# A change to a kernel

A Trainium2 kernel in raw Bass. Each change is traced through the code before it is run; then its result is given, and at the end why.

## The inputs

From the reference program:

~~~python
D_MODEL = 1024
BATCH = 1
SEQ = 128
DEPTH = 2
DEC_BATCH = 1
DEC_SEQ = 256
PAST_LEN = 128
GRID_W = 64
EPS = 1e-6
NEG_BIG = -1e30
ATTN_QBLK = 128
A_HEADS = 4
A_DIM = 32
ROPE_BASE = 10000.0
B_HEADS = 4
B_DK = 64
B_DV = 64
B_CHUNK = 32
C_HEADS = 4
C_DIM = 64
NA_WIN_H = 8
NA_WIN_W = 16
NA_QW = 16
NA_KW = NA_QW + NA_WIN_W
D_GROUPS = 4
D_GROUP_DIM = 64
A_W = A_HEADS * 2 * A_DIM
B_KW = B_HEADS * B_DK
B_VW = B_HEADS * B_DV
C_W = C_HEADS * C_DIM
D_W = D_GROUPS * D_GROUP_DIM
MIX_W = A_W + B_VW + C_W + D_W
PROJ_SPLITS = (A_W, A_W, A_W, B_KW, B_KW, B_KW, B_VW, B_VW, C_W, C_W, C_W, D_W)
PROJ_W = 3 * A_W + 3 * B_KW + 2 * B_VW + 3 * C_W + D_W
N_EXPERTS = 16
N_GROUPS = 4
TOP_K = 2
D_EXPERT = 512
kernel_name = "hybrid_dit_prefix_step"
_drawn_inputs = setup_inputs
def setup_inputs(seed: int = 0) -> dict:
    key = jax.random.key(seed)
    ks = jax.random.split(key, 26)
    f32 = jnp.float32
    nrm = lambda k, shape, s: jax.random.normal(k, shape, f32) * s
    return {
        "x_prompt": nrm(ks[0], (BATCH, SEQ, D_MODEL), 1.0),
        "x_sample": nrm(ks[1], (DEC_BATCH, DEC_SEQ, D_MODEL), 1.0),
        "cache_diff_k": nrm(ks[2], (DEC_BATCH, DEPTH, A_HEADS, PAST_LEN, 2 * A_DIM), 1.0),
        "cache_diff_v": nrm(ks[3], (DEC_BATCH, DEPTH, A_HEADS, PAST_LEN, 2 * A_DIM), 1.0),
        "cache_na_k": nrm(ks[4], (DEC_BATCH, DEPTH, C_HEADS, PAST_LEN, C_DIM), 1.0),
        "cache_na_v": nrm(ks[5], (DEC_BATCH, DEPTH, C_HEADS, PAST_LEN, C_DIM), 1.0),
        "state_hgrn": nrm(ks[6], (DEC_BATCH, DEPTH, 2, B_HEADS, B_DK, B_DV), 0.5),
        "c": nrm(ks[7], (DEC_BATCH, D_MODEL), 1.0),
        "c_ctx": nrm(ks[8], (D_MODEL,), 1.0),
        "norm1_g": 1.0 + nrm(ks[9], (DEPTH, D_MODEL), 0.05),
        "norm2_g": 1.0 + nrm(ks[10], (DEPTH, D_MODEL), 0.05),
        "ada_w": nrm(ks[11], (DEPTH, D_MODEL, 6 * D_MODEL), 0.5 * D_MODEL ** -0.5),
        "ada_b": nrm(ks[12], (DEPTH, 6 * D_MODEL), 0.02),
        "w_in": nrm(ks[13], (DEPTH, D_MODEL, PROJ_W), D_MODEL ** -0.5),
        "w_out": nrm(ks[14], (DEPTH, MIX_W, D_MODEL), MIX_W ** -0.5),
        "diff_lambda": nrm(ks[15], (DEPTH, 4, A_DIM), 0.1),
        "diff_subln_g": 1.0 + nrm(ks[16], (DEPTH, 2 * A_DIM), 0.05),
        "hgrn_lb_logits": nrm(ks[17], (DEPTH, 2, B_KW), 0.5),
        "hgrn_norm_g": 1.0 + nrm(ks[18], (DEPTH, B_DV), 0.05),
        "na_rpb": nrm(ks[19], (DEPTH, C_HEADS, 2 * NA_WIN_H - 1, 2 * NA_WIN_W - 1), 0.5),
        "router_w": nrm(ks[20], (D_MODEL, N_EXPERTS), D_MODEL ** -0.5),
        "router_b": nrm(ks[21], (N_EXPERTS,), 0.01),
        "moe_w_gate": nrm(ks[22], (DEPTH, N_EXPERTS, D_MODEL, D_EXPERT), D_MODEL ** -0.5),
        "moe_w_up": nrm(ks[23], (DEPTH, N_EXPERTS, D_MODEL, D_EXPERT), D_MODEL ** -0.5),
        "moe_w_down": nrm(ks[24], (DEPTH, N_EXPERTS, D_EXPERT, D_MODEL), D_EXPERT ** -0.5),
        "final_norm_g": 1.0 + nrm(ks[25], (D_MODEL,), 0.05),
    }
def setup_inputs(seed=0):
    import zlib
    import numpy as np
    out = dict(_drawn_inputs(seed))
    spreads = {}
    factors = {'state_hgrn': 8.0, 'hgrn_norm_g': 4.049}
    for name, (base, spread) in spreads.items():
        noise = np.random.default_rng([zlib.crc32(name.encode()), seed]).standard_normal(out[name].shape)
        drawn = base * np.exp(spread * noise) if base else spread * noise
        out[name] = __import__('jax').numpy.asarray(drawn.astype(out[name].dtype))
    for name, factor in factors.items():
        out[name] = (out[name] * factor).astype(out[name].dtype)
    return out
~~~

## The kernel

This version passes the check below. Parts that the changes do not touch are left out, as marked.

~~~python
import math
from contextlib import ExitStack
import numpy as np
import concourse.bass as bass
from concourse import mybir
F32 = mybir.dt.float32
U32 = mybir.dt.uint32
ALU = mybir.AluOpType
ACT = mybir.ActivationFunctionType
AX = mybir.AxisListType.X
P = 128
D = 1024
KC = D // P
L = 2
NT = 3
T = NT * P
H = 4
HP = 2
GRID_W = 64
EPS = 1e-6
NE = 16
FE = 512
FC = FE // P
BANKS = 8
SLOTS = 4
BLK = 4096
LEVELS = [64, 32, 16, 8, 4, 2, 1]
NLEV = len(LEVELS)
GRAM = 2 * NLEV + 1
DCOLS = 2 * NLEV * P + 4 * P + 2
TINY = 2.0 ** -60
RPB_H, RPB_W = 15, 31
RPER = 2 * GRID_W - 1
ADA_FIRST = [0, 1, 2, 3]
# ... lines 35 to 42 stand in the diff
BETWEEN = [[(l, j) for j in ADA_REST] for l in range(L)]
AHEAD = [[(l + 1, j) for j in ADA_FIRST if l + 1 < L] for l in range(L)]
PRE = [[("ada", 0, j) for j in ADA_FIRST if l == 0] + [("win", l, j) for j in WIN_ORDER[:-1]]
# ... lines 46 to 48 left out
BLOCK_NO = {blk: FIRST_BLOCK[l] + n for l in range(L) for n, blk in enumerate(PRE[l])}
MOD_ORDER = [(0, j) for j in ADA_FIRST] + [blk for l in range(L) for blk in BETWEEN[l] + AHEAD[l]]
MOD_BANK = 7
assert all(j % 4 == n % 4 for n, (_, j) in enumerate(MOD_ORDER))
assert all(len(p) % SLOTS == 0 for p in PRE) and 3 * NE % SLOTS == 0 and 3 * EXP_PER_BODY % SLOTS == 0
# ... lines 54 to 67 left out
def filler(l, at):
    kind, i = at
# ... lines 70 to 111 left out
        for job in layer_jobs(l):
# ... lines 113 to 116 left out
        for b, kind in enumerate(EJOBS):
# ... lines 118 to 120 left out
def hybrid_step(nc, x_prompt, x_sample, cache_diff_k, cache_diff_v, cache_na_k, cache_na_v, state_hgrn, ada_w, ada_b,
# ... lines 122 to 125 left out
    with ExitStack() as ctx:
        def sb(name, shape, dt=F32):
            return ctx.enter_context(nc.sbuf_tensor(name, shape, dt))
        def sem(name):
            return ctx.enter_context(nc.semaphore(name))
        ring = sb("ring", [P, SLOTS, BLK])
# ... lines 132 to 134 left out
        big = sb("big", [P, 7168])
        dbuf = sb("dbuf", [P, 2 * DCOLS])
# ... lines 137 to 153 left out
        lst = sb("lst", [P, NE, 4], U32)
        lsto = sb("lsto", [P, 4], U32)
        pay = sb("pay", [P, NT, 2, 4], U32)
        slotu = sb("slotu", [P, NT, 2], U32)
        ovt = sb("ovt", [1, 1 + 2 * MAXOV], mybir.dt.int32)
        rtmp = sb("rtmp", [P, 512])
        small = sb("small", [P, 290])
        ps = ctx.enter_context(nc.psum_tensor("ps", [P, BANKS, 512], F32))
        def carve(buf, at, *shape):
            names = "abcde"[:len(shape)]
            v = buf[:, at:at + int(np.prod(shape))]
            if len(shape) == 1:
                return v
            return v.rearrange(f"p ({' '.join(names)}) -> p {' '.join(names)}", **dict(zip(names, shape)))
        def strided(v, offset, *dims):
            return bass.AP(v.tensor, v.offset + offset, [list(v.ap[0])] + [list(d) for d in dims])
        tok = carve(big, 0, NT, PTOK)
        cqT = carve(big, NT * PTOK, HP, T)
        ckT = carve(big, NT * PTOK + HP * T, HP, 4 * P)
        xn = carve(big, 0, NT, D)
        htok = carve(big, 0, NT, D)
# ... lines 175 to 183 stand in the diff
            return v.rearrange("p (q a k) -> p q k a", q=4, k=KC)
        yr = carve(big, 0, NT, 2, D)
        junk = carve(big, 2 * NT * D, D)
# ... lines 187 to 193 left out
        Z = carve(dbuf, 0, 2, HP, T)
        E = carve(dbuf, 2 * HP * T, 2, HP, T)
        F = carve(dbuf, 4 * HP * T, 2, HP, T)
        dec = [dbuf[:, u * DCOLS:(u + 1) * DCOLS] for u in range(2)]
        prob = carve(dbuf, 0, 2, 2, T)
        wmix = carve(dbuf, 4 * T, 2, T)
        scb = carve(dbuf, 6 * T, 2, T)
        wT = carve(dbuf, 8 * T, 2, T)
# ... lines 202 to 212 stand in the diff
        nkout = carve(rtmp, 0, H, 64)
        stout = carve(gate[:, 1, :], 0, HP, 2, 64)
        o = [0]
# ... lines 216 to 219 left out
        ident = cst(P)
# ... lines 221 to 265 left out
        cnt, novv, pin, pexc, ex2 = (rtr(NE) for _ in range(5))
# ... lines 267 to 272 left out
        full = [sem(f"bank{b}_filled") for b in range(BANKS)]
        free = [sem(f"bank{b}_read_out") for b in range(BANKS)]
        landed = [sem(f"slot{s}_landed") for s in range(SLOTS)]
        d_x, d_const, d_par, d_row, d_out = (sem(n) for n in ("x_landed", "consts_landed", "params_landed", "rows_landed", "outputs_stored"))
        d_st, d_y = sem("scan_states_stored"), sem("y_stored")
        d_tabs = sem("masks_and_records_landed")
        d_skew = sem("skew_rows_written")
        d_tab, d_hrow, d_slot, d_lst = (sem(n) for n in ("table_cleared", "hidden_rows_stored", "slots_scattered", "slot_lists_landed"))
        d_yr = [sem(f"expert_rows_landed{t}") for t in range(NT)]
        d_g = [sem(f"gathered{i}") for i in range(2)]
        d_sc = [sem(f"expert_rows_stored{i}") for i in range(2)]
        s_sel, s_pay, s_ovt = (sem(n) for n in ("choices_ready", "slots_ready", "overflow_table_ready"))
        sync_passed, pool_passed = sem("sync_passed"), sem("pool_passed")
        ov = [{k: sem(f"ov{l}_{k}") for k in ("weights_landed", "tensor", "vector", "scalar", "list_landed", "gathered", "stored")} for l in range(L)]
        table = nc.dram_tensor("slot_table", (NE * T, 4), U32, kind="Internal").ap()
        hrow = nc.dram_tensor("hidden_rows", (T, D), F32, kind="Internal").ap()
        yrow = nc.dram_tensor("expert_rows", (2 * T, D), F32, kind="Internal").ap()
        skew = nc.dram_tensor("skew_rows", (L * H * RPB_H, GRID_W, RPER), F32, kind="Internal").ap()
        d_cache, d_state, d_bias, d_fin = (sem(n) for n in ("cache_landed", "state_landed", "bias_landed", "final_gain_landed"))
        ch_dve, ch_act, ch_pool = (sem(n) for n in ("vector_step", "scalar_step", "pool_step"))
        s_expc, s_sc, s_lbl, s_lbe = (sem(n) for n in ("exp_c_ready", "silu_c_ready", "init_exponents_ready", "init_exps_ready"))
        s_ss, s_ms, s_ln, s_xn = (sem(n) for n in ("sumsq_ready", "meansq_ready", "rstd_guess_ready", "xnorm_ready"))
        s_mod, s_e, s_f, s_lf = (sem(n) for n in ("modulation_ready", "exp_z_ready", "forget_ready", "log_forget_ready"))
        s_q, s_diff, s_dec, s_X, s_att = (sem(n) for n in ("q_ready", "exponents_ready", "decays_ready", "operands_ready", "b_scores_ready"))
        s_rope, s_bias, s_mx, s_pr, s_w = (sem(n) for n in ("rope_done", "bias_masked", "neg_max_ready", "c_latent_probs_ready", "weights_ready"))
        s_pss, s_pln, s_post = (sem(n) for n in ("sub_meansq_ready", "sub_rstd_guess_ready", "subnorm_ready"))
        s_rows = sem("modulation_blocks_read")
        s_diag, s_sq, s_rstd = sem("gate_diagonals_ready"), sem("head_squares_ready"), sem("head_rstd_ready")
        s_x, s_rl, s_re, s_y = (sem(n) for n in ("residual_done", "logits_ready", "router_exp_ready", "result_ready"))
        def bank(job, i=0):
            b, nth = place[job]
            return b, nth + i
        def begin(pe, job, i=0):
            b, nth = bank(job, i)
            if place[job][1] > 1:
                pe.wait_ge(free[b], nth - 1)
            return ps[:, b, :]
        def ready(eng, job, i=0):
            b, nth = bank(job, i)
            eng.wait_ge(full[b], nth)
            return ps[:, b, :]
        def moved(eng, job, i=0):
            b, nth = bank(job, i)
            eng.wait_ge(free[b], nth)
        def release(eng, ins, job, i=0):
            b, nth = bank(job, i)
            ins.then_inc(free[b], 1)
            eng.wait_ge(free[b], nth)
# ... lines 321 to 325 left out
                last_job[("wout", l, j)] = ("wo", l, j, NT - 1)
        def block_read(sp, blk):
            if blk[0] == "ada":
# ... lines 329 to 335 stand in the diff
            for n, m in enumerate(LEVELS):
                M, nb = 2 * m, P // (2 * m)
                ref = strided(c2, m, [129, 2], [M, nb], [0, m])
# ... lines 339 to 341 left out
            at = NLEV * 2 * P
            step(eng.tensor_copy(out[:, at:at + P], c2[:, 1:129]))
            step(eng.tensor_copy(out[:, at + 3 * P:at + 4 * P], c2[:, 129:257]))
            step(eng.tensor_scalar(out[:, at + P:at + 2 * P], c2[:, 129:257], -1.0, c2[:, 257:258], ALU.mult, ALU.add))
            step(eng.tensor_scalar(out[:, at + 2 * P:at + 3 * P], c2[:, 1:129], -1.0, c2[:, 128:129], ALU.mult, ALU.add))
            eng.tensor_copy(out[:, at + 4 * P:at + 4 * P + 2], strided(c2, 128, [129, 2])).then_inc(s_diff, 1)
            eng.wait_ge(s_diff, l * len(UNITS) + u + 1)
        def gate_of(e):
            at = slice(e, e + 1) if isinstance(e, int) else bass.ds(e, 1)
            return lst[:, at, 2].bitcast(F32)
        def stored(eng, l, i, c):
            n = 16 * (NE // 2 * l + c // 2)
            if isinstance(i, int):
                if n + 16 * (EXP_PER_BODY // 2) * i > 0:
                    eng.wait_ge(d_sc[c % 2], n + 16 * (EXP_PER_BODY // 2) * i)
            else:
                eng.wait_ge(d_sc[c % 2], i * (16 * (EXP_PER_BODY // 2)) + n)
        block = ctx.enter_context(nc.Block())
        @block.sync
        def _(sp):
            sp.dma_start(par[:, :], params).then_inc(d_par, 16)
            for l in range(L):
                for i_n, (kind, m, j) in enumerate(PRE[l]):
                    n = FIRST_BLOCK[l] + i_n
# ... lines 366 to 373 stand in the diff
                    if kind == "ada":
                        g, b = j // 4, j % 4
                        sp.dma_start(ring[:, n % SLOTS, :].rearrange("p (k n) -> p k n", k=2),
                                     ada_w[m, 2 * P * b:2 * P * (b + 1), 2048 * g:2048 * (g + 1)].rearrange("(k p) n -> p k n", p=P)
                                     ).then_inc(landed[n % SLOTS], 16)
                        continue
                    src = (w_in if kind == "win" else w_out)[l, :, j * 512:(j + 1) * 512]
                    sp.dma_start(ring[:, n % SLOTS, :].rearrange("p (k n) -> p k n", k=KC),
                                 src.rearrange("(k p) n -> p k n", p=P)).then_inc(landed[n % SLOTS], 16)
# ... lines 383 to 405 stand in the diff
                n_ov = sp.value_load(ovt[0:1, 0:1], min_val=0, max_val=MAXOV)
                with sp.If(n_ov > 0):
                    with sp.Fori(0, n_ov) as r:
                        e = sp.value_load(ovt[0:1, bass.ds(r + 1, 1)], min_val=0, max_val=NE - 1)
                        for q, view in enumerate((gview, uview, dview)):
                            dst = ring[:, q, :].rearrange("p (k n) -> p k n", k=(KC, KC, FC)[q])
                            sp.dma_start(dst, view[e]).then_inc(o_["weights_landed"], 16)
                        sp.wait_ge(o_["tensor"], 4 * r + 4)
                        sp.sem_inc(sync_passed, 1)
            sp.wait_ge(s_y, 1)
            sp.dma_start(y_prompt[0], xn[:, 0, :]).then_inc(d_y, 16)
            sp.dma_start(y_sample[0].rearrange("(t p) d -> p t d", p=P), xn[:, 1:3, :]).then_inc(d_y, 16)
            sp.wait_ge(d_y, 32)
            sp.wait_ge(d_out, 16 * 4 * L)
        @block.gpsimd
        def _(pool):
            n_pool = [0]
            def step(ins):
                n_pool[0] += 1
                ins.then_inc(ch_pool, 1)
                pool.wait_ge(ch_pool, n_pool[0])
# ... lines 427 to 432 left out
            pool.wait_ge(landed[SLOTS - 1], 16)
            pool.dma_start(mk[:, :, :], masks.rearrange("p (g n) -> p g n", g=GRAM)).then_inc(d_tabs, 16)
            pool.dma_start(pay[:, :, :, :], slots0[:, 4 * NE * NT:].rearrange("p (t k w) -> p t k w", t=NT, k=2)).then_inc(d_tabs, 16)
            for l in range(L):
                if l:
                    moved(pool, ("ao", l - 1, len(ATT) - 1))
                for n, src in enumerate((cache_diff_k, cache_diff_v, cache_na_k, cache_na_v)):
                    pool.dma_start(cachek[:, n, :, :], src[0, l].rearrange("h p d -> p h d")).then_inc(d_cache, 16)
# ... lines 441 to 472 left out
                for h in range(H):
                    for qt in range(2):
                        for r2 in range(2):
                            at = ((l * H + h) * RPB_H + 7 - 2 * qt - r2) * GRID_W * RPER + GRID_W - 1
                            src = bass.AP(skew.tensor, skew.offset + at, [[RPER - 1, GRID_W], [GRID_W * RPER, 4], [1, GRID_W]])
                            pool.dma_start(bias[64 * r2:64 * r2 + 64, h, qt, :, :], src).then_inc(d_bias, 16)
# ... lines 479 to 512 left out
                pool.dma_start(table.rearrange("(p r) w -> p (r w)", p=P), slots0[:, 0:4 * NE * NT]).then_inc(d_tab, 16)
                pool.wait_ge(d_tab, 16 * (l + 1))
                pool.wait_ge(s_pay, l + 1)
                for t in range(NT):
                    for k in range(2):
# ... lines 518 to 528 stand in the diff
                    if e + 2 < NE:
                        ready(pool, ("xt1", l), e)
                        gather(e + 2)
# ... lines 532 to 538 stand in the diff
                n_ov = pool.value_load(ovt[0:1, 0:1], min_val=0, max_val=MAXOV)
                with pool.If(n_ov > 0):
# ... lines 541 to 554 stand in the diff
                for b in range(2):
                    pool.wait_ge(d_sc[b], 16 * (NE // 2) * (l + 1))
                for t in range(NT):
                    pool.dma_start(yr[:, t, :, :], yrow[2 * t * P:2 * (t + 1) * P].rearrange("(p k) d -> p k d", k=2)).then_inc(d_yr[t], 16)
# ... lines 559 to 561 left out
        @block.scalar
        def _(act):
            n_act = [0]
            def step(ins):
                n_act[0] += 1
                ins.then_inc(ch_act, 1)
                act.wait_ge(ch_act, n_act[0])
            def rstd_guess(a, b, s_in, n_in, s_done):
                act.wait_ge(s_in, n_in)
                step(act.activation(lnv[:, a:b], ms[:, a:b], ACT.Ln))
                act.activation(rs[:, a:b], lnv[:, a:b], ACT.Exp, scale=-0.5).then_inc(s_done, 1)
# ... lines 573 to 589 left out
            def rows_out(q, rows=rows):
                if q:
                    ready(act, ("mod", q - 1))
                act.wait_ge(s_rows, 4 * (q + 1))
                act.activation(rows, ps[:, MOD_BANK, :], ACT.Copy).then_inc(free[MOD_BANK], 1)
# ... lines 595 to 610 left out
            act.wait_ge(d_par, 16)
            act.activation(e1, par_c, ACT.Exp, scale=-1.0).then_inc(s_expc, 1)
            for l in range(L):
# ... lines 614 to 624 left out
                act.activation(E, Z, ACT.Exp, scale=-1.0).then_inc(s_e, 1)
# ... lines 626 to 687 left out
                for t in range(NT):
                    for h2 in range(2):
                        copy_out(oB[:, t * H + h2:(t + 1) * H:2, :], ("bo", l, t, h2),
                                 src=lambda p: p[:, 0:P].rearrange("p (a b) -> p a b", a=HP))
# ... lines 692 to 695 left out
                for i in range(len(ATT) + 3):
                    if i < len(ATT):
# ... lines 698 to 705 left out
                        else:
                            scale = 32 ** -0.5 if m == "A" else 64 ** -0.5
# ... lines 708 to 715 left out
                    if i >= 3:
# ... lines 717 to 719 left out
                        dst = (oA if m == "A" else oC)[:, t * H + h, :]
# ... lines 721 to 735 left out
                for t in range(NT):
                    copy_out(hidden_half(t, 1), ("hb", l, t, 1), src=by_row)
                for t in range(NT):
                    moved(act, ("hb", l, t, 0))
                act.dma_start(hrow.rearrange("(t p) d -> p t d", p=P), htok).then_inc(d_hrow, 16)
                act.wait_ge(s_rl, l + 1)
                act.activation(score, logit, ACT.Exp, scale=-1.0).then_inc(s_re, 1)
# ... lines 743 to 777 stand in the diff
            n_dve = [0]
            def step(ins):
                n_dve[0] += 1
                ins.then_inc(ch_dve, 1)
                dve.wait_ge(ch_dve, n_dve[0])
# ... lines 783 to 788 left out
            def normalize(n):
                dve.wait_ge(s_ss, n + 1)
                dve.tensor_scalar(ms[:, 0:NT], ss[:, 0:NT], 1.0 / D, EPS, ALU.mult, ALU.add).then_inc(s_ms, 1)
# ... lines 792 to 832 left out
            def operands(l, u):
# ... lines 834 to 842 left out
                at = NLEV * 2 * P
# ... lines 844 to 846 left out
                kk = strided(d_, at + 2 * P, [P, 2], [1, P])
                step(dve.tensor_tensor(kk, kk, strided(k0, 0, [HP * T, 2], [1, P]), ALU.mult))
                step(dve.tensor_copy(gdec[:, u, :], d_[:, at + 4 * P:at + 4 * P + 2]))
                dve.tensor_tensor(d_[:, at:at + P], k0, kT[:, 1, hp, t * P:(t + 1) * P], ALU.add).then_inc(s_X, 1)
# ... lines 851 to 883 left out
            dve.wait_ge(d_par, 16)
            dve.tensor_tensor(scp[:, :, 0:2], par_c, e1, ALU.mult).then_inc(s_sc, 1)
            dve.wait_ge(d_const, 16)
            for l in range(L):
# ... lines 888 to 952 left out
                for i in range(len(ATT) + 3):
                    if i < len(ATT):
# ... lines 955 to 968 left out
                        else:
                            nm = 2 if m == "A" else 1
                            scale = 32 ** -0.5 if m == "A" else 64 ** -0.5
# ... lines 972 to 974 left out
                            dve.tensor_scalar(nmx[:, i % 2, 0:nm], mx[:, i % 2, 0:nm], -scale, None, ALU.mult).then_inc(s_mx, 1)
# ... lines 976 to 1074 left out
                dve.tensor_copy(slotu[:, :, :], slotf).then_inc(s_pay, 1)
                if AHEAD[l]:
                    modulation(group(*AHEAD[l][-1]))
# ... lines 1078 to 1083 stand in the diff
                def over_experts(v):
                    return v.unsqueeze(1).broadcast_to([P, MAXOV, NE])
                step(dve.tensor_tensor(mat, over_experts(pexc), rb, ALU.is_le))
                step(dve.tensor_tensor(mat2, over_experts(pin), rb, ALU.is_gt))
# ... lines 1088 to 1091 left out
                step(dve.tensor_scalar(mat2, mat2, float(CAP), float(CAP), ALU.mult, ALU.add))
# ... lines 1093 to 1095 left out
                step(dve.tensor_copy(ovt[0:1, 0:1], pin[0:1, NE - 1:NE]))
                step(dve.tensor_copy(ovt[0:1, 1:1 + MAXOV], oeid[0:1, :]))
                dve.tensor_copy(ovt[0:1, 1 + MAXOV:1 + 2 * MAXOV], orow[0:1, :]).then_inc(s_ovt, 1)
# ... lines 1099 to 1123 stand in the diff
                    with dve.Fori(0, n_ov) as r:
                        def sub(ins, n):
# ... lines 1126 to 1139 stand in the diff
                for t in range(NT):
                    dve.wait_ge(d_yr[t], 16 * (l + 1))
                    y = yr[:, t, 0, :]
# ... lines 1143 to 1148 left out
            dve.tensor_tensor(xn, xn, gate[:, 0, :].unsqueeze(1).broadcast_to([P, NT, D]), ALU.mult).then_inc(s_y, 1)
        @block.tensor
        def _(pe):
            def slot(l, kind, j):
                n = BLOCK_NO[(kind, l, j)]
                pe.wait_ge(landed[n % SLOTS], 16 * (n // SLOTS + 1))
                return ring[:, n % SLOTS, :].rearrange("p (k n) -> p k n", k=KC)
            def fill(ins, job, i=0):
                ins.then_inc(full[bank(job, i)[0]], 1)
            def matmuls(out, pairs):
                for n, (a, b) in enumerate(pairs):
                    ins = pe.matmul(out, a, b, start=(n == 0), stop=(n == len(pairs) - 1))
                return ins
            def mod_rows(l, j):
# ... lines 1163 to 1170 left out
                ins.then_inc(s_rows, 1)
# ... lines 1172 to 1202 left out
            for l in range(L):
# ... lines 1204 to 1215 left out
                def b_products(u):
                    t, hp = UNITS[u]
                    d_, at = dec[u % 2], NLEV * 2 * P
# ... lines 1219 to 1224 left out
                    def grams(g):
                        halves = [(("gram", l, u, h2, g), slice(64 * h2, 64 * h2 + 64)) for h2 in range(2)]
                        banks = [begin(pe, job) for job, _ in halves]
                        for k in range(4 * g, min(4 * g + 4, GRAM)):
                            last = []
# ... lines 1230 to 1319 left out
                for hp in range(HP):
                    kc = cachek[:, 0, 2 * hp:2 * hp + 2, :].rearrange("p a b -> p (a b)")
# ... lines 1322 to 1329 left out
                for i in range(len(ATT) + 3):
# ... lines 1331 to 1344 left out
                            kw = {"tile_position": (r.start, 0)} if m == "A" else {}
                            fill(pe.matmul(p[:, 0:nk], q[r, hp, t * P:(t + 1) * P], k[r, hp, keys], start=True, stop=True, **kw), job)
                    if 0 <= i - 2 < len(ATT):
                        m, t, h = ATT[i - 2]
                        pe.wait_ge(s_w, l * len(ATT) + i - 1)
                        src = wmix[:, i % 2, :] if m == "A" else prob[:, i % 2, 0, :]
# ... lines 1351 to 1366 left out
                for c in range(6):
                    src = (oA, oB, oC)[c // 2].rearrange("p (t h) c -> p t (h c)", t=NT)
# ... lines 1369 to 1393 left out
                fill(ins, job)
# ... lines 1395 to 1397 left out
                p = begin(pe, job)
                pe.wait_ge(s_sel, l + 1)
                for t in range(NT):
                    matmuls(p[:, t * NE:(t + 1) * NE], [(ones, selm[:, b, :]) for b in range(t)] + [(tri, selm[:, t, :])])
                fill(matmuls(p[:, NT * NE:(NT + 1) * NE], [(ones, selm[:, b, :]) for b in range(NT)]), job)
# ... lines 1403 to 1449 stand in the diff
                with pe.If(n_ov > 0):
                    for b, kind in enumerate(EJOBS):
                        moved(pe, (kind, l), NE - 1)
# ... lines 1453 to 1473 stand in the diff
    def dft(n):
        ang = 2 * np.pi * (np.outer(np.arange(n), np.arange(n)) % n) / n
        return np.cos(ang), np.sin(ang)
# ... lines 1477 to 1491 left out
    kc = np.arange(GRID_W)
# ... lines 1493 to 1544 left out
~~~

## The check

Each version is built for the chip and then run in the instruction-level simulator with its race detector on. The run must end, and the outputs must be finite and agree with the reference within bounds. A version can fail by a data race, a semaphore race, a deadlock, NaN or inf, wrong values, a read of memory that it has not written, or a refusal by the build. The simulator fills memory that was never written with NaN and refuses most reads of bytes that still belong to an earlier tile. The race detector takes semaphore waits and drains, with what follows from them, as order. Queue order serves between TensorE's matmuls and transposes, except in the row-tile case below; on another engine it does not order a compute instruction's write after an earlier compute instruction's read, whatever the distance. It also counts as data races, when nothing orders them, two engines on one PSUM bank and 32-partition quadrant, reads included; two matmuls from different row tiles of one tiling mode into one bank and quadrant; and two Pool instructions in which different Q7 cores both read or both write the same 16 partitions, the cores being counted from each operand's start partition. A wait on an engine's compute instruction covers its earlier compute instructions. Most reads of SBUF or PSUM bytes last written under another tensor's name are refused, padding included.

## Change 1, to the kernel above

~~~diff
--- before.py
+++ after.py
@@ -35,8 +35,9 @@
 ADA_REST = list(range(4, 12))
 WIN_ORDER = [2, 1, 3, 0, 4, 5]
 EXP_PER_BODY = 4
-CAP = P
-MAXOV = 5
+CAP = 96
+MAXOV = 7
+QT = 32
 NOWHERE = 1 << 20
 EJOBS = ["xt0", "xt1", "zt", "a", "dn0", "dn1", "u"]
 NBODY = NE // EXP_PER_BODY
@@ -175,9 +176,8 @@
         ybuf = carve(big, NT * D, 2, D)
         sS = carve(big, NT * D + 2 * D, FE)
         zb = carve(big, NT * D + 2 * D + FE, FE)
-        zb_by_f = zb.rearrange("p (c q) -> p q c", c=FC)
-        def by_f(v):
-            return v.rearrange("p (q c) -> p q c", c=FC)
+        zb_by_f = zb.rearrange("p (q c) -> p c q", c=FC)
+        sU = carve(big, NT * D + 2 * D + 2 * FE, FE)
         def hidden_half(t, b):
             return htok[:, t, :].rearrange("p (k q a) -> p q k a", k=KC, q=KC)[:, 4 * b:4 * b + 4]
         def by_row(v):
@@ -202,11 +202,11 @@
         oB = carve(dbuf, 10 * T, NT * H, 64)
         squares = carve(mprod[:, :, :].rearrange("p a b -> p (a b)"), 0, NT * H, 64)
         xg = carve(dbuf, 0, 2, D)
-        hTg = carve(dbuf, 2 * D, KC, P)
-        zTg = carve(dbuf, 2 * D + KC * P, FC, P)
+        hTg = carve(dbuf, 2 * D, 2, KC, CAP)
+        zTg = carve(dbuf, 2 * D + 2 * KC * CAP, FC, CAP)
         mflat = mprod[:, :, :].rearrange("p a b -> p (a b)")
         diag = carve(mflat, 0, 2, 4, P)
-        rows2 = carve(dbuf, 2 * D + KC * P + FC * P, 512)
+        rows2 = carve(dbuf, 2 * D + 2 * KC * CAP + FC * CAP, 512)
         rows = gate[:, 0, 0:512]
         lamt = carve(mflat, 0, L, 4, 32)
         Ud = carve(hT[:, :, :].rearrange("p a b -> p (a b)"), 0, 2, 768)
@@ -329,7 +329,15 @@
                 sp.wait_ge(s_rows, MOD_ORDER.index(blk[1:]) + 1)
             else:
                 ready(sp, last_job[blk])
-        EXPERT_LAST = ["a", "u", "dn1"]
+        def queued(q):
+            if q < 2:
+                return ("a", "u")[q], 0
+            if q == 3 * NE - 1:
+                return "dn1", NE - 1
+            e, kind = divmod(q + 1, 3)
+            return ("a", "u", "dn1")[kind], e - (kind == 2)
+        def queue_place(kind, e):
+            return next(q for q in range(3 * NE) if queued(q) == (kind, e))
         def exponents(eng, step, l, u):
             t, hp = UNITS[u]
             c2, out = C2[:, hp, t, :], dec[u % 2]
@@ -366,8 +374,8 @@
                     if i_n >= SLOTS:
                         block_read(sp, PRE[l][i_n - SLOTS])
                     elif n >= SLOTS:
-                        q = 3 * NE - SLOTS + i_n
-                        ready(sp, (EXPERT_LAST[q % 3], l - 1), q // 3)
+                        kind_, e_ = queued(3 * NE - SLOTS + i_n)
+                        ready(sp, (kind_, l - 1), e_)
                     if l and i_n == 1:
                         for t in range(NT):
                             sp.wait_ge(d_yr[t], 16 * l)
@@ -383,23 +391,16 @@
                 gview = moe_w_gate[l].rearrange("e (p k) n -> e p k n", p=P)
                 uview = moe_w_up[l].rearrange("e (p k) n -> e p k n", p=P)
                 dview = moe_w_down[l].rearrange("e (p k) n -> e p k n", p=P)
-                def expert_block(e, i, q, first):
+                for q in range(3 * NE):
                     slot = (len(PRE[l]) + q) % SLOTS
-                    if first and q < SLOTS:
+                    if q < SLOTS:
                         block_read(sp, PRE[l][len(PRE[l]) - SLOTS + q])
                     else:
-                        back = q - SLOTS
-                        ready(sp, (EXPERT_LAST[back % 3], l), i * EXP_PER_BODY + back // 3)
-                        if not first:
-                            sp.wait_ge(d_par, 16)
-                    src = (gview, uview, dview)[q % 3][e]
-                    dst = ring[:, slot, :].rearrange("p (k n) -> p k n", k=(KC, KC, FC)[q % 3])
-                    sp.dma_start(dst, src).then_inc(landed[slot], 16)
-                for q in range(3 * EXP_PER_BODY):
-                    expert_block(q // 3, 0, q, True)
-                with sp.Fori(1, NBODY) as i:
-                    for q in range(3 * EXP_PER_BODY):
-                        expert_block(i * EXP_PER_BODY + q // 3, i, q, False)
+                        kind_, e_ = queued(q - SLOTS)
+                        ready(sp, (kind_, l), e_)
+                    kind_, e_ = queued(q)
+                    src, kc = {"a": (gview, KC), "u": (uview, KC), "dn1": (dview, FC)}[kind_]
+                    sp.dma_start(ring[:, slot, :].rearrange("p (k n) -> p k n", k=kc), src[e_]).then_inc(landed[slot], 16)
                 o_ = ov[l]
                 ready(sp, ("dn1", l), NE - 1)
                 sp.wait_ge(s_ovt, l + 1)
@@ -518,11 +519,11 @@
                         pool.indirect_dma_start(table, bass.IndirectOffsetOnAxis(slotu[:, t, k:k + 1], 0), pay[:, t, k, :],
                                                 None).then_inc(d_slot, 16)
                 pool.wait_ge(d_slot, 16 * 2 * NT * (l + 1))
-                pool.dma_start(lst[:, :, :], table.rearrange("(e s) w -> s e w", e=NE)[0:CAP]).then_inc(d_lst, 16)
+                pool.dma_start(lst[0:CAP, :, :], table.rearrange("(e s) w -> s e w", e=NE)[0:CAP]).then_inc(d_lst, 16)
                 pool.wait_ge(d_lst, 16 * (l + 1))
                 pool.wait_ge(d_hrow, 16 * (l + 1))
                 def gather(e):
-                    pool.indirect_dma_start(xg[:, e % 2, :], None, hrow, bass.IndirectOffsetOnAxis(lst[:, e, 0:1], 0)).then_inc(d_g[e % 2], 16)
+                    pool.indirect_dma_start(xg[0:CAP, e % 2, :], None, hrow, bass.IndirectOffsetOnAxis(lst[0:CAP, e, 0:1], 0)).then_inc(d_g[e % 2], 16)
                 gather(0)
                 gather(1)
                 for e in range(NE + 1):
@@ -532,7 +533,7 @@
                     if e:
                         moved(pool, ("dn0", l), e - 1)
                         moved(pool, ("dn1", l), e - 1)
-                        pool.indirect_dma_start(yrow, bass.IndirectOffsetOnAxis(lst[:, e - 1, 1:2], 0), ybuf[:, (e - 1) % 2, :], None,
+                        pool.indirect_dma_start(yrow, bass.IndirectOffsetOnAxis(lst[0:CAP, e - 1, 1:2], 0), ybuf[0:CAP, (e - 1) % 2, :], None,
                                                 bounds_check=2 * T - 1, oob_is_err=False).then_inc(d_sc[(e - 1) % 2], 16)
                 o_ = ov[l]
                 pool.wait_ge(s_ovt, l + 1)
@@ -541,14 +542,14 @@
                     for b in range(2):
                         pool.wait_ge(d_sc[b], 16 * (NE // 2) * (l + 1))
                     with pool.Fori(0, n_ov) as r:
-                        row = pool.value_load(ovt[0:1, bass.ds(r + (1 + MAXOV), 1)], min_val=0, max_val=(NE - 1) * T + 2 * CAP)
-                        pool.dma_start(lsto[:, :], table[bass.ds(row, CAP)]).then_inc(o_["list_landed"], 16)
+                        row = pool.value_load(ovt[0:1, bass.ds(r + (1 + MAXOV), 1)], min_val=0, max_val=(NE - 1) * T + 3 * CAP)
+                        pool.dma_start(lsto[0:CAP, :], table[bass.ds(row, CAP)]).then_inc(o_["list_landed"], 16)
                         pool.wait_ge(o_["list_landed"], 16 * r + 16)
                         pool.sem_inc(pool_passed, 1)
-                        pool.indirect_dma_start(xg[:, 0, :], None, hrow, bass.IndirectOffsetOnAxis(lsto[:, 0:1], 0)).then_inc(o_["gathered"], 16)
+                        pool.indirect_dma_start(xg[0:CAP, 0, :], None, hrow, bass.IndirectOffsetOnAxis(lsto[0:CAP, 0:1], 0)).then_inc(o_["gathered"], 16)
                         pool.wait_ge(o_["vector"], 4 * r + 4)
                         pool.sem_inc(pool_passed, 1)
-                        pool.indirect_dma_start(yrow, bass.IndirectOffsetOnAxis(lsto[:, 1:2], 0), ybuf[:, 0, :], None,
+                        pool.indirect_dma_start(yrow, bass.IndirectOffsetOnAxis(lsto[0:CAP, 1:2], 0), ybuf[0:CAP, 0, :], None,
                                                 bounds_check=2 * T - 1, oob_is_err=False).then_inc(o_["stored"], 16)
                         pool.wait_ge(o_["stored"], 16 * r + 16)
                         pool.sem_inc(pool_passed, 1)
@@ -743,35 +744,43 @@
                 if AHEAD[l]:
                     rows_out(group(*AHEAD[l][-1]), rows2)
                 act.wait_ge(d_lst, 16 * (l + 1))
-                def copy(dst, job, e):
-                    p = ready(act, job, e)
-                    release(act, act.activation(dst, p, ACT.Copy), job, e)
-                def expert(i, es, first=False, last=False):
+                def turned_out(e, at):
+                    p = ready(act, ("xt1", l), e)
+                    release(act, act.activation(hTg[:, at, 4:8, :].rearrange("p a b -> p (a b)"), p[:, 0:4 * CAP], ACT.Copy), ("xt1", l), e)
+                def expert(i, es, first=False, last=False, next_=True):
                     e = i * EXP_PER_BODY + es
                     if not last:
-                        copy(hTg[:, 4:8, :].rearrange("p a b -> p (a b)"), ("xt1", l), e)
+                        p = ready(act, ("a", l), e)
+                        if not first:
+                            moved(act, ("u", l), e - 1)
+                        act.activation(sS[0:CAP], p[0:CAP], ACT.Silu)
+                        release(act, act.activation(sU[2 * QT:CAP], p[CAP:P], ACT.Copy), ("a", l), e)
                     if not first:
-                        copy(zTg.rearrange("p a b -> p (a b)"), ("zt", l), e - 1)
-                    if not last:
-                        p = ready(act, ("a", l), e)
-                        release(act, act.activation(sS, p, ACT.Silu), ("a", l), e)
+                        p = ready(act, ("zt", l), e - 1)
+                        release(act, act.activation(zTg.rearrange("p a b -> p (a b)"), p[:, 0:FC * CAP], ACT.Copy), ("zt", l), e - 1)
+                    if next_:
+                        turned_out(e + 1, (es + 1) % 2)
                     if not first:
                         p = ready(act, ("dn0", l), e - 1)
                         stored(act, l, i, es - 1)
-                        release(act, act.activation(ybuf[:, (es - 1) % 2, 0:512], p, ACT.Copy, scale=gate_of(e - 1)), ("dn0", l), e - 1)
+                        act.activation(ybuf[0:CAP, (es - 1) % 2, 0:512], p[0:CAP], ACT.Copy)
+                        release(act, act.activation(ybuf[2 * QT:CAP, (es - 1) % 2, 512:1024], p[CAP:P], ACT.Copy), ("dn0", l), e - 1)
+                turned_out(0, 0)
                 for e in range(EXP_PER_BODY):
                     expert(0, e, first=(e == 0))
-                with act.Fori(1, NBODY) as i:
+                with act.Fori(1, NBODY - 1) as i:
                     for e in range(EXP_PER_BODY):
                         expert(i, e)
-                expert(NBODY, 0, last=True)
+                for e in range(EXP_PER_BODY):
+                    expert(NBODY - 1, e, next_=(e < EXP_PER_BODY - 1))
+                expert(NBODY, 0, last=True, next_=False)
                 o_ = ov[l]
                 act.wait_ge(s_ovt, l + 1)
                 n_ov = act.value_load(ovt[0:1, 0:1], min_val=0, max_val=MAXOV)
                 with act.If(n_ov > 0):
                     with act.Fori(0, n_ov) as r:
                         act.wait_ge(o_["tensor"], 4 * r + 2)
-                        act.activation(sS, ps[:, 2, :], ACT.Silu).then_inc(o_["scalar"], 1)
+                        act.activation(sS[0:CAP], ps[0:CAP, 2, :], ACT.Silu).then_inc(o_["scalar"], 1)
             sum_squares(2 * L)
         @block.vector
         def _(dve):
@@ -1078,6 +1087,8 @@
                 step(dve.tensor_scalar(novv, cnt, float(CAP), None, ALU.is_gt))
                 step(dve.tensor_scalar(ex2, cnt, float(2 * CAP), None, ALU.is_gt))
                 step(dve.tensor_tensor(novv, novv, ex2, ALU.add))
+                step(dve.tensor_scalar(ex2, cnt, float(3 * CAP), None, ALU.is_gt))
+                step(dve.tensor_tensor(novv, novv, ex2, ALU.add))
                 step(dve.tensor_tensor_scan(pin, ones[:, 0:NE], novv, 0.0, ALU.mult, ALU.add))
                 step(dve.tensor_tensor(pexc, pin, novv, ALU.subtract))
                 rb = ridx.unsqueeze(2).broadcast_to([P, MAXOV, NE])
@@ -1099,25 +1110,35 @@
                 dve.wait_ge(s_ovt, l + 1)
                 dve.wait_ge(s_pay, l + 1)
                 dve.wait_ge(d_lst, 16 * (l + 1))
-                def expert(i, es, first=False, last=False):
+                def turned_out(e, at):
+                    p = ready(dve, ("xt0", l), e)
+                    release(dve, dve.tensor_copy(hTg[:, at, 0:4, :].rearrange("p a b -> p (a b)"), p[:, 0:4 * CAP]), ("xt0", l), e)
+                def expert(i, es, first=False, last=False, next_=True):
                     e = i * EXP_PER_BODY + es
+                    if next_:
+                        turned_out(e + 1, (es + 1) % 2)
                     if not last:
-                        p = ready(dve, ("xt0", l), e)
-                        release(dve, dve.tensor_copy(hTg[:, 0:4, :].rearrange("p a b -> p (a b)"), p), ("xt0", l), e)
+                        p = ready(dve, ("u", l), e)
+                        step(dve.tensor_copy(sU[0:2 * QT], p[0:2 * QT]))
+                        step(dve.tensor_tensor(sU[0:2 * QT], sU[0:2 * QT], p[2 * QT:P], ALU.add))
+                        moved(dve, ("a", l), e)
+                        release(dve, dve.scalar_tensor_tensor(out=zb[0:CAP], in0=sS[0:CAP], scalar=gate_of(e)[0:CAP], in1=sU[0:CAP],
+                                                              op0=ALU.mult, op1=ALU.mult), ("u", l), e)
                     if not first:
                         p = ready(dve, ("dn1", l), e - 1)
                         stored(dve, l, i, es - 1)
-                        release(dve, dve.tensor_scalar(ybuf[:, (es - 1) % 2, 512:1024], p, gate_of(e - 1), None, ALU.mult), ("dn1", l), e - 1)
-                    if not last:
-                        p = ready(dve, ("u", l), e)
-                        moved(dve, ("a", l), e)
-                        release(dve, dve.tensor_tensor(zb_by_f, by_f(sS), by_f(p), ALU.mult), ("u", l), e)
+                        half = ybuf[0:2 * QT, (es - 1) % 2, 512:1024]
+                        step(dve.tensor_copy(half, p[0:2 * QT]))
+                        release(dve, dve.tensor_tensor(half, half, p[2 * QT:P], ALU.add), ("dn1", l), e - 1)
+                turned_out(0, 0)
                 for e in range(EXP_PER_BODY):
                     expert(0, e, first=(e == 0))
-                with dve.Fori(1, NBODY) as i:
+                with dve.Fori(1, NBODY - 1) as i:
                     for e in range(EXP_PER_BODY):
                         expert(i, e)
-                expert(NBODY, 0, last=True)
+                for e in range(EXP_PER_BODY):
+                    expert(NBODY - 1, e, next_=(e < EXP_PER_BODY - 1))
+                expert(NBODY, 0, last=True, next_=False)
                 o_ = ov[l]
                 n_ov = dve.value_load(ovt[0:1, 0:1], min_val=0, max_val=MAXOV)
                 with dve.If(n_ov > 0):
@@ -1126,14 +1147,15 @@
                             ins.then_inc(o_["vector"], 1)
                             dve.wait_ge(o_["vector"], 4 * r + n)
                         dve.wait_ge(o_["tensor"], 4 * r + 1)
-                        sub(dve.tensor_copy(hTg, ps[:, 0:2, :].rearrange("p a (b c) -> p (a b) c", c=P)), 1)
+                        sub(dve.tensor_copy(hTg[:, 0, :, :].rearrange("p (a b) c -> p a (b c)", a=2), ps[:, 0:2, 0:4 * CAP]), 1)
                         dve.wait_ge(o_["tensor"], 4 * r + 2)
                         dve.wait_ge(o_["scalar"], r + 1)
-                        sub(dve.tensor_tensor(zb_by_f, by_f(sS), by_f(ps[:, 3, :]), ALU.mult), 2)
+                        sub(dve.scalar_tensor_tensor(out=zb[0:CAP], in0=sS[0:CAP], scalar=lsto[0:CAP, 2:3].bitcast(F32), in1=ps[0:CAP, 3, :],
+                                                     op0=ALU.mult, op1=ALU.mult), 2)
                         dve.wait_ge(o_["tensor"], 4 * r + 3)
-                        sub(dve.tensor_copy(zTg.rearrange("p a b -> p (a b)"), ps[:, 4, :]), 3)
+                        sub(dve.tensor_copy(zTg.rearrange("p a b -> p (a b)"), ps[:, 4, 0:FC * CAP]), 3)
                         dve.wait_ge(o_["tensor"], 4 * r + 4)
-                        sub(dve.tensor_scalar(ybuf[:, 0, :], ps[:, 5:7, :].rearrange("p a b -> p (a b)"), lsto[:, 2:3].bitcast(F32), None, ALU.mult), 4)
+                        sub(dve.tensor_copy(ybuf[0:CAP, 0, :], ps[0:CAP, 5:7, :].rearrange("p a b -> p (a b)")), 4)
                 for s in range(2):
                     for b in range(2):
                         moved(dve, ("gbc", l, 1, s, b))
@@ -1403,47 +1425,75 @@
                 if AHEAD[l]:
                     mod_turn(group(*AHEAD[l][-1]), rows2)
                 n0 = FIRST_BLOCK[l] + len(PRE[l])
-                def expert(i, es, first=False, last=False):
+                def turn(kind, e, srcs):
+                    p = begin(pe, (kind, l), e)
+                    for n, s in enumerate(srcs):
+                        ins = pe.transpose(p[:, n * CAP:(n + 1) * CAP], s, ident[0:CAP, 0:CAP])
+                    fill(ins, (kind, l), e)
+                def turn_rows(i, es):
+                    pe.wait_ge(d_g[es % 2], i * (16 * EXP_PER_BODY // 2) + 16 * (NE // 2 * l + es // 2 + 1))
+                    for b in range(2):
+                        turn(f"xt{b}", i * EXP_PER_BODY + es, [xg[0:CAP, es % 2, k * P:(k + 1) * P] for k in range(4 * b, 4 * b + 4)])
+                def quarter(p, g, a, w, start, stop):
+                    return pe.matmul(p[QT * g:QT * (g + 1), :], a, w, start=start, stop=stop, tile_position=(0, QT * g))
+                def expert(i, es, first=False, last=False, next_=True):
                     e = i * EXP_PER_BODY + es
-                    def block_of(c, q):
-                        n = n0 + 3 * c + q
-                        pe.wait_ge(landed[n % SLOTS], i * (16 * 3 * EXP_PER_BODY // SLOTS) + 16 * (n // SLOTS + 1))
-                        return ring[:, n % SLOTS, :].rearrange("p (k n) -> p k n", k=(KC, KC, FC)[q])
-                    def turn(kind, e_, srcs):
-                        p = begin(pe, (kind, l), e_)
-                        for n, s in enumerate(srcs):
-                            ins = pe.transpose(p[:, n * P:(n + 1) * P], s, ident)
-                        fill(ins, (kind, l), e_)
+                    def block(kind, back, kc):
+                        if first or last:
+                            n = n0 + queue_place(kind, e - back)
+                            pe.wait_ge(landed[n % SLOTS], 16 * (n // SLOTS + 1))
+                        else:
+                            n = n0 + 3 * es + {"a": -1, "u": 0, "dn1": 1}[kind]
+                            pe.wait_ge(landed[n % SLOTS], i * (16 * 3 * EXP_PER_BODY // SLOTS) + 16 * (n // SLOTS + 1))
+                        return ring[:, n % SLOTS, :].rearrange("p (k n) -> p k n", k=kc)
                     if not last:
-                        half = i * (16 * EXP_PER_BODY // 2) + 16 * (NE // 2 * l + es // 2 + 1)
-                        pe.wait_ge(d_g[es % 2], half)
                         for b in range(2):
-                            turn(f"xt{b}", e, [xg[:, es % 2, k * P:(k + 1) * P] for k in range(4 * b, 4 * b + 4)])
+                            moved(pe, (f"xt{b}", l), e)
+                        h = hTg[:, es % 2, :, :]
+                        wg = block("a", 0, KC)
+                        wu = block("u", 0, KC)
+                        p = begin(pe, ("a", l), e)
+                        for k in range(KC):
+                            for g in range(4):
+                                third = min(g, 2)
+                                ins = quarter(p, g, h[:, k, QT * third:QT * (third + 1)], (wg if g < 3 else wu)[:, k, :], k == 0, k == KC - 1)
+                        fill(ins, ("a", l), e)
                     if not first:
                         moved(pe, ("u", l), e - 1)
-                        turn("zt", e - 1, [zb[:, f * P:(f + 1) * P] for f in range(FC)])
+                        turn("zt", e - 1, [zb_by_f[0:CAP, f, :] for f in range(FC)])
+                    if next_:
+                        turn_rows(i, es + 1)
                     if not last:
-                        w = block_of(es, 0)
-                        p = begin(pe, ("a", l), e)
-                        for b in range(2):
-                            moved(pe, (f"xt{b}", l), e)
-                        fill(matmuls(p, [(hTg[:, k, :], w[:, k, :]) for k in range(KC)]), ("a", l), e)
+                        p = begin(pe, ("u", l), e)
+                        for k in range(KC // 2):
+                            for g in range(4):
+                                third, kk = g % 2, k + (KC // 2) * (g // 2)
+                                ins = quarter(p, g, h[:, kk, QT * third:QT * (third + 1)], wu[:, kk, :], k == 0, k == KC // 2 - 1)
+                        fill(ins, ("u", l), e)
                     if not first:
-                        w = block_of(es - 1, 2)
+                        w = block("dn1", 1, FC)
                         moved(pe, ("zt", l), e - 1)
-                        for b in range(2):
-                            p = begin(pe, (f"dn{b}", l), e - 1)
-                            fill(matmuls(p, [(zTg[:, f, :], w[:, f, b * 512:(b + 1) * 512]) for f in range(FC)]), (f"dn{b}", l), e - 1)
-                    if not last:
-                        w = block_of(es, 1)
-                        p = begin(pe, ("u", l), e)
-                        fill(matmuls(p, [(hTg[:, k, :], w[:, k, :]) for k in range(KC)]), ("u", l), e)
+                        p = begin(pe, ("dn0", l), e - 1)
+                        for f in range(FC):
+                            for g in range(4):
+                                third, b = min(g, 2), g // 3
+                                ins = quarter(p, g, zTg[:, f, QT * third:QT * (third + 1)], w[:, f, b * 512:(b + 1) * 512], f == 0, f == FC - 1)
+                        fill(ins, ("dn0", l), e - 1)
+                        p = begin(pe, ("dn1", l), e - 1)
+                        for f in range(FC // 2):
+                            for g in range(4):
+                                third, ff = g % 2, f + (FC // 2) * (g // 2)
+                                ins = quarter(p, g, zTg[:, ff, QT * third:QT * (third + 1)], w[:, ff, 512:1024], f == 0, f == FC // 2 - 1)
+                        fill(ins, ("dn1", l), e - 1)
+                turn_rows(0, 0)
                 for e in range(EXP_PER_BODY):
                     expert(0, e, first=(e == 0))
-                with pe.Fori(1, NBODY) as i:
+                with pe.Fori(1, NBODY - 1) as i:
                     for e in range(EXP_PER_BODY):
                         expert(i, e)
-                expert(NBODY, 0, last=True)
+                for e in range(EXP_PER_BODY):
+                    expert(NBODY - 1, e, next_=(e < EXP_PER_BODY - 1))
+                expert(NBODY, 0, last=True, next_=False)
                 o_ = ov[l]
                 pe.wait_ge(s_ovt, l + 1)
                 n_ov = pe.value_load(ovt[0:1, 0:1], min_val=0, max_val=MAXOV)
@@ -1453,21 +1503,21 @@
                     with pe.Fori(0, n_ov) as r:
                         pe.wait_ge(o_["gathered"], 16 * r + 16)
                         for k in range(KC):
-                            ins = pe.transpose(ps[:, k // 4, (k % 4) * P:(k % 4 + 1) * P], xg[:, 0, k * P:(k + 1) * P], ident)
+                            ins = pe.transpose(ps[:, k // 4, (k % 4) * CAP:(k % 4 + 1) * CAP], xg[0:CAP, 0, k * P:(k + 1) * P], ident[0:CAP, 0:CAP])
                         ins.then_inc(o_["tensor"], 1)
                         pe.wait_ge(o_["vector"], 4 * r + 1)
                         pe.wait_ge(o_["weights_landed"], 48 * r + 48)
                         wg, wu = (ring[:, q, :].rearrange("p (k n) -> p k n", k=KC) for q in range(2))
                         wd = ring[:, 2, :].rearrange("p (k n) -> p k n", k=FC)
-                        matmuls(ps[:, 2, :], [(hTg[:, k, :], wg[:, k, :]) for k in range(KC)])
-                        matmuls(ps[:, 3, :], [(hTg[:, k, :], wu[:, k, :]) for k in range(KC)]).then_inc(o_["tensor"], 1)
+                        matmuls(ps[0:CAP, 2, :], [(hTg[:, 0, k, :], wg[:, k, :]) for k in range(KC)])
+                        matmuls(ps[0:CAP, 3, :], [(hTg[:, 0, k, :], wu[:, k, :]) for k in range(KC)]).then_inc(o_["tensor"], 1)
                         pe.wait_ge(o_["vector"], 4 * r + 2)
                         for f in range(FC):
-                            ins = pe.transpose(ps[:, 4, f * P:(f + 1) * P], zb[:, f * P:(f + 1) * P], ident)
+                            ins = pe.transpose(ps[:, 4, f * CAP:(f + 1) * CAP], zb_by_f[0:CAP, f, :], ident[0:CAP, 0:CAP])
                         ins.then_inc(o_["tensor"], 1)
                         pe.wait_ge(o_["vector"], 4 * r + 3)
                         for b in range(2):
-                            ins = matmuls(ps[:, 5 + b, :], [(zTg[:, f, :], wd[:, f, b * 512:(b + 1) * 512]) for f in range(FC)])
+                            ins = matmuls(ps[0:CAP, 5 + b, :], [(zTg[:, f, :], wd[:, f, b * 512:(b + 1) * 512]) for f in range(FC)])
                         ins.then_inc(o_["tensor"], 1)
                         pe.wait_ge(o_["vector"], 4 * r + 4)
 def constants():
~~~

### Trace

1. Hunks in order.
   - Constants: `CAP` 128→96, `MAXOV` 5→7, new `QT=32`.
   - `big`: `zb_by_f` regrouped, `sU` added. `dbuf`: `hTg` becomes two buffers of 8×96, `zTg` 4×96, `rows2` moves.
   - `queued`/`queue_place` give the ring order; the SP expert loop is unrolled over 48 blocks.
   - Pool: `lst`, `lsto`, gathers and scatters use partitions 0:96.
   - ACT and DVE: new `turned_out`, split copies of banks `a`, `u`, `dn0`, `dn1`; the gate moves to `zb`.
   - Router: a third overflow threshold.
   - PE: column-tiled `quarter` matmuls, early `turn_rows`, loops `Fori(1, NBODY - 1)` with the last body unrolled. Overflow code resized.

2. Space. `DCOLS` = 14·128+512+2 = 2306, so `dbuf` has 4612 columns. `hTg` is 2048..3584, `zTg` 3584..3968, `rows2` 3968..4480, which fits. In `big`, `sS` is 5120..5632, `zb` 5632..6144, `sU` 6144..6656, of 7168.

3. Is `sU` or `rows2` laid over live data? `yr` ends at 6144, so only `junk` and the attention operands share `sU`. `ckT` is read by PE before the expert matmuls, and both writers of `sU` wait on banks filled later by PE. The next `junk` use follows the residual made after the experts. `rows2` overlaps `oB`, but ACT writes it after `act.wait_ge(s_rl, l + 1)`, and the logits come from the output of the mixer that consumed `oB`. Lines 187 to 193 are left out and could carve more; the printed lines show no clash.

4. Overflow count. There are 2·384 = 768 assignments. Each extra block costs at least 96 more tokens: seven experts at 97 use 679, eight would need 776. The mix 289+289+190 gives 3+3+1 = 7. So 7 suffices. A count is at most 384 = 4·96, so three thresholds suffice, and the largest row is `15*T + 288`. `ovt` holds 1+14 entries, filled by 0:1, 1:8, 8:15. Each new DVE instruction is inside `step`, which orders the rewrite of `ex2`. The sizes of `mat` and `ridx` are in left-out lines; nothing printed contradicts them.

5. Ring order. `queued` gives q=0 a0, 1 u0, 2 a1, 3 u1, 4 dn1(0), 5 a2, 6 u2, 7 dn1(1), up to 44 a15, 45 u15, 46 dn1(14), 47 dn1(15). PE uses 3e−1, 3e, 3e+1 for a(e), u(e), dn1(e−1): e=1 gives 2, 3, 4. At i=2, es=0 the block is n0−1 plus 24, or q=23: divmod(24,3) = (8,0), a8. The wait adds i·48 = 2·3·16, matching 24/4 = 6 refills. The last call looks up dn1(15) = 47. All agree.

6. Can the ring overwrite a block still read, or lock? Block q waits on q−4: q=5 on u0, q=6 on a1, q=7 on u1, q=8 on dn1(0). `wu` is now read by both bank `a` and bank `u` matmuls; its slot waits on `u`, the later. `w` for down is released on `dn1`, after `dn0`. For u(e) the wait is on a(e−1), for a(e) on dn1(e−3), for dn1(e−1) on u(e−1), all earlier than PE's need. The next layer waits for q 44..47. Each `landed` semaphore has one load in flight, since PE waited for the previous one before producing the awaited fill.

7. First trips. PE: rows 0, a0, rows 1, u0; then a1, zt0, rows 2, u1, dn0(0), dn1(0). ACT: xt1(0), a0, xt1(1), a1, zt0, xt1(2), dn0(0). DVE: xt0(0), xt0(1), u0, xt0(2), u1, dn1(0). zt0 needs u0 moved, which DVE does before asking for xt0(2). ACT takes a1 after u0 moved. No circle. Middle bodies 1 and 2 repeat this; body 3 uses `next_` false at e=15, and 16 row turns match 16 copies on each engine.

8. Gathers. `turn_rows(i, 4)` waits 32i+16(8l+3) on `d_g[0]`: expert 4i+4 is the (2i+3)th even gather. Gather e+2 is issued after xt1(e) is filled, so its `xg` half is free and its semaphore has a single transfer outstanding.

9. Write after read on the operands.
   - `hTg[(e+1)%2]` is overwritten after xt0/xt1(e+1) fills, which PE issues after u(e−1), the last reader.
   - `zb` for e waits for u(e), issued after zt(e−1).
   - `zTg` for e−1 waits for zt(e−1), issued after dn(e−2).
   - `sS` and `sU[64:96]` wait on `moved(act, ("u", l), e - 1)`, DVE's last reader.
   - DVE's read of `sU[64:96]` waits `moved(dve, ("a", l), e)`; `sU[0:64]` is ordered by `step`.

10. Arithmetic. Bank `a`: quarters 0–2 hold the gate rows 0:96 over k 0..7; quarter 3 holds the up rows 64:96. Bank `u`: quarters 0,1 take k 0..3 and quarters 2,3 take k 4..7 for rows 0:64; DVE adds the halves. `dn0` has rows 0:96 of the first 512 columns, plus rows 64:96 of the second 512 in quarter 3, and `dn1` supplies rows 0:64. The copies move exactly these ranges. The gate multiplies `zb` before a linear product, so the product is unchanged.

11. Does one quarter's `start=True` clear another's sum? The Trainium skill's PSUM page gives `first_mm` a zero region of one bank times the quadrants written. Each quarter owns one quadrant, so they stay separate. All have K=128, hence row tile 0; the same page allows different column tiles in one bank. ACT alone reads `a`, `dn0`; DVE alone reads `u`, `dn1`, after the last fill.

12. Feature order. `zb_by_f[:, f, :]` takes columns 4q+f; `dview` puts feature 4p+k on partition p, index k. They match, and the overflow path transposes the same view.

13. Operands. The sum `half + p[64:128]` has one SBUF and one PSUM input. The VectorE page's quadrant rule concerns two SBUF inputs. In `scalar_tensor_tensor` the SBUF inputs and scalar all start at partition 0. Starts 64 and 96 carry 64 and 32 partitions. Transposes have 96 input partitions, a 96×96 identity and 4·96 = 384 output columns.

14. `ybuf`. ACT and DVE both call `stored`; for e−1 it awaits (e−1)//2 earlier scatters of that parity. Pool waits `dn0` and `dn1` moved; ACT's first copy is covered by its second's increment. Partitions 96:128 are neither written nor read.

15. Overflow body. `tensor` and `vector` still step 4 per trip. `lsto` is read at stage 2, behind gathered and tensor waits. The 2×384 PSUM source matches `hTg[:, 0]` viewed as [2, 384]. Every destination is 0:96.

16. Weighing: no printed fault stands. The riskiest new access is the `hTg` double buffer refilled while PE runs u(e), closed by the xt fill issued after u(e−1). Residual doubt lies in left-out router sizes and in column-tiled fp32 operands at the build. The forecast is a pass.

Verdict before the run: it passes the check (chance of passing: 84 in 100).

### Result

The version failed with a data race.

~~~text
RaceCondition: Single-core race (core 0)
READ(big) without proper synchronization with prior op WRITE(big) which is DVE instruction #698, but this READ is only synchronized with DVE instructions through #697.
Prior Instruction I-4647 : DVE TensorCopy wait:S[bank6_filled]>=R[DVE_tmp_4644] out=[dt.float32@big_set+6144:[[7168, 64], [1, 512]]] in=[dt.float32@ps_set+3072:[[4096, 64], [1, 512]]]  update:S[vector_step]++1
Current Instruction I-4649 : DVE TensorTensor wait:S[vector_step]>=484 out=[dt.float32@big_set+6144:[[7168, 64], [1, 512]]] in=[dt.float32@big_set+6144:[[7168, 64], [1, 512]], dt.float32@ps_set+265216:[[4096, 64], [1, 512]]] op=AluOpType.add  update:S[vector_step]++1
~~~

## Trying a fix

The add into `sU[0:64]` waits for `vector_step` at the constant 484, yet the preceding copy, DVE #698, is not covered; its own wait on `bank6_filled` takes a register, so it lies in `dve.Fori(1, NBODY - 1)`. The `step` helper counts in Python while the code is traced. Four experts with three steps each add 12 to `n_dve`, but two trips add 24 to the semaphore. On the second trip the constants of the first are already reached, and everything after the loop waits 12 too low. The change set this off by calling `step` inside `expert`, for `sU` twice and for the `dn1` half of `ybuf` once. A repair can supply waits that grow with the trip. Two semaphores private to these steps do so, and restore `vector_step` for later code as well.

~~~diff
--- before.py
+++ after.py
@@ -291,4 +291,5 @@
         d_cache, d_state, d_bias, d_fin = (sem(n) for n in ("cache_landed", "state_landed", "bias_landed", "final_gain_landed"))
         ch_dve, ch_act, ch_pool = (sem(n) for n in ("vector_step", "scalar_step", "pool_step"))
+        ch_up, ch_down = sem("up_half_step"), sem("down_half_step")
         s_expc, s_sc, s_lbl, s_lbe = (sem(n) for n in ("exp_c_ready", "silu_c_ready", "init_exponents_ready", "init_exps_ready"))
         s_ss, s_ms, s_ln, s_xn = (sem(n) for n in ("sumsq_ready", "meansq_ready", "rstd_guess_ready", "xnorm_ready"))
@@ -1111,4 +1112,10 @@
                 dve.wait_ge(s_pay, l + 1)
                 dve.wait_ge(d_lst, 16 * (l + 1))
+                def up_step(ins, i, es, n):
+                    ins.then_inc(ch_up, 1)
+                    dve.wait_ge(ch_up, i * (2 * EXP_PER_BODY) + (2 * NE * l + 2 * es + n))
+                def down_step(ins, i, es):
+                    ins.then_inc(ch_down, 1)
+                    dve.wait_ge(ch_down, i * EXP_PER_BODY + (NE * l + es))
                 def turned_out(e, at):
                     p = ready(dve, ("xt0", l), e)
@@ -1120,6 +1127,6 @@
                     if not last:
                         p = ready(dve, ("u", l), e)
-                        step(dve.tensor_copy(sU[0:2 * QT], p[0:2 * QT]))
-                        step(dve.tensor_tensor(sU[0:2 * QT], sU[0:2 * QT], p[2 * QT:P], ALU.add))
+                        up_step(dve.tensor_copy(sU[0:2 * QT], p[0:2 * QT]), i, es, 1)
+                        up_step(dve.tensor_tensor(sU[0:2 * QT], sU[0:2 * QT], p[2 * QT:P], ALU.add), i, es, 2)
                         moved(dve, ("a", l), e)
                         release(dve, dve.scalar_tensor_tensor(out=zb[0:CAP], in0=sS[0:CAP], scalar=gate_of(e)[0:CAP], in1=sU[0:CAP],
@@ -1129,5 +1136,5 @@
                         stored(dve, l, i, es - 1)
                         half = ybuf[0:2 * QT, (es - 1) % 2, 512:1024]
-                        step(dve.tensor_copy(half, p[0:2 * QT]))
+                        down_step(dve.tensor_copy(half, p[0:2 * QT]), i, es)
                         release(dve, dve.tensor_tensor(half, half, p[2 * QT:P], ALU.add), ("dn1", l), e - 1)
                 turned_out(0, 0)
~~~

Each wait now equals the increments issued so far: two per expert for `ch_up`, one per finished expert for `ch_down`, offset by 32 and 16 in the second layer. The unrolled bodies pass a plain integer, and the last call asks for 16, the sixteenth down copy. The risks are two more semaphores and more register-valued waits in the loop. A fault later in the second trip, the overflow path or layer 1 may still be hidden, but none shows in printed lines. Chance of passing: 85 in 100.

The patched version passed the check.

The run confirms that the trip-dependent waits on `ch_up` and `ch_down` remove the race and that no further fault is reported; the patched version was not run on a chip. The patch cures the fault at all three `step` calls and gives up no part of the change. No run tested the `down_step` hunk alone. "Waits 12 too low" holds from the end of layer 0's loop up to layer 1's loop; after layer 1's loop the shortfall would be 24.

## Why change 1 failed

A count used as a same-engine wait must, on each trip, be out of reach until the awaited instruction has made its increment, and within reach of the increments issued before the wait. The rule against the unwaited read comes from the check and from the Trainium skill's VectorE page, where DRAIN does not make a same-engine read-after-write safe. Before the change the DVE expert body held no `step`: its instructions were ordered by `release`, whose wait carries `e`.

The full 512-column pair may survive on a chip (not run). The surplus outlives the loop, however: every later `step` wait, including layer 1's 16-column `novv` chain, can pass early, and the page measured stale reads of a `[P,1]` scalar operand, and of a tile's tail, written by the DVE instruction just before. Harm is therefore likely.

The trace in hindsight. Step 9 went wrong. It closed the read of `sU[0:64]` with "`sU[0:64]` is ordered by `step`". That assumed a helper sound in unrolled code stays sound in a hardware loop. The printed body `n_dve[0] += 1` followed by `dve.wait_ge(ch_dve, n_dve[0])` has no term in `i`, while the other waits in the body have one, as `stored` does. The overflow loop's own helper also shows the need: `dve.wait_ge(o_["vector"], 4 * r + n)`. Evaluating the wait for i=1 and i=2 would have exposed it.

Step 14 visited `ybuf` for its scatters but not `step(dve.tensor_copy(half, p[0:2 * QT]))`, which has the same defect. Step 4's claim that `step` orders the `ex2` rewrite holds for layer 0 only, because layer 1 reaches that chain with the semaphore already ahead of the constants. Step 15's "Every destination is 0:96" is false as well, though harmless: the copies into `hTg` and `zTg` and the transposes into PSUM write all 128 partitions, with 96 columns for each block. Steps 5, 8 and 11 hold. The trace named no fault at all, so step 16's "no printed fault stands" falls with step 9.

To carry over. When a change puts a build-time counting helper such as `step` inside a `Fori` body, evaluate its wait for the second trip. Then compare the semaphore with the counter after the loop, since the surplus also weakens every later wait on that semaphore.
